# A change to a kernel

A Trainium2 kernel in raw Bass. Each change is traced through the code before it is run; then its result is given, and at the end why.

## The inputs

From the reference program:

~~~python
D_MODEL = 1024
BATCH = 1
SEQ = 256
DEPTH = 1
DEC_BATCH = 8
DEC_SEQ = 1
PAST_LEN = 2048
PAGE_SIZE = 128
N_BRANCH = 4
BR_WIDTH = D_MODEL // 2
N_GROUPS = 4
GROUP_CH = BR_WIDTH // N_GROUPS
CHUNK = 128
CONV_B_WIDTH = 3
POOL_WINDOWS = (2, 4, 8, 16)
POOL_STATE = max(POOL_WINDOWS) - 1
CONF_WIDTH = 31
N_EXPERTS = 64
TOP_K = 8
N_EXPERT_GROUPS = 8
TOPK_GROUPS = 4
D_EXPERT = D_MODEL // 4
D_SHARED = D_EXPERT
ROUTED_SCALE = 2.5
EPS = 1e-6
A_COLS = 2 * BR_WIDTH
B_COLS = 3 * BR_WIDTH
C_COLS = BR_WIDTH
D_COLS = 2 * BR_WIDTH
G_COLS = N_BRANCH * D_MODEL
IN_COLS = A_COLS + B_COLS + C_COLS + D_COLS + G_COLS
IN_SPLITS = (A_COLS, A_COLS + B_COLS, A_COLS + B_COLS + C_COLS, A_COLS + B_COLS + C_COLS + D_COLS)
kernel_name = "hybrid_gated_conv_pool_chunkmlp_moe_decoder_step"
~~~

The reference program's inputs, by name, type and shape:

~~~text
x_prompt: float32 [1, 256, 1024]
x_sample: float32 [8, 1, 1024]
state_conv: float32 [1, 8, 2, 512]
state_pool: float32 [1, 8, 15, 512]
state_conf: float32 [1, 8, 30, 512]
c_prompt: float32 [1, 1024]
c_sample: float32 [8, 1024]
ada_w: float32 [1, 1024, 6144]
ada_b: float32 [1, 6144]
norm1_g: float32 [1, 1024]
norm2_g: float32 [1, 1024]
w_in: float32 [1, 1024, 8192]
sgu_ln_g: float32 [1, 512]
sgu_ln_b: float32 [1, 512]
sgu_w: float32 [1, 4, 128, 128]
sgu_b: float32 [1, 4, 128]
conv_w: float32 [1, 3, 512]
pool_w: float32 [1, 4, 128, 128]
pool_scale: float32 [1, 512]
conf_w: float32 [1, 31, 512]
conf_b: float32 [1, 512]
conf_ln_g: float32 [1, 512]
conf_ln_b: float32 [1, 512]
w_branch: float32 [1, 4, 512, 1024]
w_out: float32 [1, 1024, 1024]
router_w: float32 [1, 1024, 64]
router_bias: float32 [1, 64]
e_gate: float32 [1, 64, 1024, 256]
e_up: float32 [1, 64, 1024, 256]
e_down: float32 [1, 64, 256, 1024]
s_gate: float32 [1, 1024, 256]
s_up: float32 [1, 1024, 256]
s_down: float32 [1, 256, 1024]
final_g: float32 [1024]
~~~

## The kernel

This version passes the check below. Parts that the changes do not touch are left out, as marked.

~~~python
from contextlib import ExitStack
import numpy as np
import concourse.bass as bass
from concourse import mybir
F32 = mybir.dt.float32
F32R = mybir.dt.float32r
I32 = mybir.dt.int32
BF16 = mybir.dt.bfloat16
ALU = mybir.AluOpType
ACT = mybir.ActivationFunctionType
AX = mybir.AxisListType
P = 128
D = 1024
# ... lines 14 to 17 left out
NS = 8
TOK = SEQ + NS
TILES = [(0, P), (P, P), (2 * P, NS)]
NC_ROWS = NS + 1
HC, HP, HF = 2, 15, 30
NE = 64
NG = 8
# ... lines 25 to 28 left out
BLK = 512
# ... lines 30 to 48 left out
FINAL_ORDER = (2, 0, 1)
# ... lines 50 to 105 left out
UNROLL = 4
# ... lines 107 to 109 left out
FIXED = 2
GROUPS = NE // UNROLL - 1
LIGHT_GROUPS = 2
FULL_GROUPS = GROUPS - LIGHT_GROUPS
# ... lines 114 to 116 left out
LARGE = FIXED + FULL_GROUPS
OVER_QUARTER = LARGE + FULL_GROUPS + 2 * LIGHT_GROUPS + 1
# ... lines 119 to 125 stand in the diff
SAMPLE_TILE = 32
SLOTF = 2 * KT * FE + 2 * D
LISTC = 6
TOK_HI = 256
def bass_decoder_step(nc, x_prompt, x_sample, state_conv, state_pool, state_conf, c_prompt, c_sample,
# ... lines 131 to 136 left out
    with ExitStack() as ctx:
        def sb(name, shape, dt=F32):
            return ctx.enter_context(nc.sbuf_tensor(name, shape, dt))
        twins = {}
        def sb_twin(name, shape):
            t = sb(name, shape)
            at = nc.sbuf_base - 4 * int(np.prod(shape[1:]))
            twins[name] = nc.alloc_sbuf_tensor_at(name + "_r", shape, F32R, offset=at)
            return t
        def as_r(ap):
            return bass.AP(tensor=twins[ap.tensor.name], offset=ap.offset, ap=ap.ap)
        def sem(name):
            return ctx.enter_context(nc.semaphore(name))
        psum = ctx.enter_context(nc.psum_tensor("psum", [P, NBANK, 512], F32))
# ... lines 151 to 170 left out
        poolH = take(CT * NS * HP).rearrange("p (c s h) -> p c s h", c=CT, h=HP)
        confH = take(CT * NS * HF).rearrange("p (c s h) -> p c s h", c=CT, h=HF)
# ... lines 173 to 179 stand in the diff
        mid = sb_twin("mid", [P, 5 * D + 64])
        AT_V = CT * TOK
# ... lines 182 to 187 left out
        ada_room = [rooms[:, a * KT * BLK:(a + 1) * KT * BLK] for a in range(3)] + [early[:, 0:KT * BLK], mid[:, AT_V:AT_V + KT * BLK]]
# ... lines 189 to 235 left out
        idx = sb("idx", [P, UNROLL, 1], I32)
        scatter_row = sb("scatter_row", [P, UNROLL, 1], I32)
        gcol = sb("gcol", [P, UNROLL, 1])
        token_of = sb("token_of", [P, 2])
# ... lines 240 to 256 left out
        token_order = in_mid(TOK)
# ... lines 258 to 275 left out
        to_token = hTf[:, 1536:1536 + 2 * TOK].rearrange("p (a t) -> p a t", a=2)
# ... lines 277 to 279 left out
        rest = slot_gate[:, :, 0, :]
        sh_silu = mTf[:, 0:2 * TOK].rearrange("p (j t) -> p j t", j=2)
# ... lines 282 to 287 stand in the diff
        bank_full = [sem(f"bank_full{b}") for b in range(NBANK)]
        bank_free = [sem(f"bank_free{b}") for b in range(NBANK)]
# ... lines 290 to 296 stand in the diff
                   x_norm h_split v_ready ws_ready ld_param pooled_ready g2_rows dconv_ready sq_ready
                   y_split m_split sel_ready h_raw oh_ready list_done shared_taken act_ready
# ... lines 299 to 301 left out
                   silu_ready x_silu fin_red fin_sq dve_chain ld_mod sg_used  xgt_act xgt_dve actT_ready sort_in sort_rank job_ready ld_prow x_shift""".split()
        S = {n: sem(n) for n in names}
# ... lines 304 to 318 left out
        def rows_of(i, t, n, a, b):
            return mod[0:n, i * D + a:i * D + b] if t == 2 else bc[0:n, i, a:b]
        def need(eng, sem_, value):
            if not isinstance(value, int) or value > 0:
                eng.wait_ge(sem_, value)
# ... lines 324 to 349 left out
        def rows_used(i, j):
            if isinstance(i, int) and i == 0:
                return ROWS_OF_FIRST_JOB[j]
            return (ROWS_OF_LIGHT_JOB if isinstance(i, int) and i <= LIGHT_GROUPS else ROWS_OF_JOB)[j]
# ... lines 354 to 359 stand in the diff
        up_v = e_up[0].rearrange("e (p k) f -> e p (k f)", k=KT)
        down_v = e_down[0].rearrange("e (p j) n -> e p (j n)", j=2)
# ... lines 362 to 365 left out
        def extra_passes(eng, longest, step, prepare=None, finish=None):
            with eng.If(longest > CAP):
                if prepare:
                    prepare()
                for r in range(1, ROUNDS):
                    with eng.Fori(0, NE) as e:
                        step(r, e, NE * (r - 1) + e)
                if finish:
                    finish()
        def rows_of_last(j):
            n = rows_used(LAST, j)
            return slice(LAST_ROWS_AT[j], LAST_ROWS_AT[j] + n)
        block = ctx.enter_context(nc.Block())
        @block.sync
        def _(sp):
# ... lines 381 to 436 left out
            sp.dma_start(sh_dn, s_down[0].rearrange("(p j) n -> p j n", j=2)).then_inc(S["sh_down_load"], 16)
# ... lines 438 to 450 left out
            sp.wait_ge(S["h2_stored"], 3 * 16)
# ... lines 452 to 461 left out
            def reload(i, s):
                n = UNROLL * i + s
                e = expert_of(i, s)
                sp.wait_ge(S["up_done"], n - 3)
                load_gate_up(e, s)
                pi, ps = (i if s else i - 1), (s - 1) % UNROLL
# ... lines 468 to 470 left out
                sp.wait_ge(S["down_done"], 2 * (n - 4))
# ... lines 472 to 478 left out
            sp.wait_ge(S["down_done"], 2 * (NE - 4))
            load_down(final, UNROLL - 1)
            def extra(r, job, n):
                sp.wait_ge(S["x_xt"], n + 1)
                e = sp.value_load(order_i[0:1, bass.ds(job, 1)], min_val=0, max_val=NE - 1)
                for at, view in ((0, gate_v), (2048, up_v), (4096, down_v)):
                    sp.dma_start(wexp[:, 0, at:at + 2048], view[bass.ds(e, 1)].rearrange("e p n -> (e p) n")).then_inc(S["x_w"], 16)
            def load_added():
                sp.wait_ge(S["x_sc"], 16 * NE * (ROUNDS - 1))
                for t, (t0, n) in enumerate(TILES):
                    sp.dma_start(fin_extra[0:n, t], y_odd[t0:t0 + n]).then_inc(S["x_fin"], 16)
            sp.wait_ge(S["down_done"], 2 * NE)
            extra_passes(sp, longest_list(sp), extra, finish=load_added)
            for m, t in enumerate(FINAL_ORDER):
                t0, n = TILES[t]
                sp.wait_ge(S["fin_ready"], m + 1)
                dst = y_sample[:, 0, :] if t == 2 else y_prompt[0, t0:t0 + n, :]
                sp.dma_start(dst, x_sb[0:n, t, :]).then_inc(S["out_done"], 16)
            sp.wait_ge(S["out_done"], 3 * 16)
        @block.gpsimd
        def _(pool):
# ... lines 500 to 506 left out
            g.affine_select(out=ident[:], in_=ident[:], compare_op=ALU.not_equal, fill=1.0, base=0,
                            pattern=[[-1, P]], channel_multiplier=1).then_inc(S["consts"], 1)
# ... lines 509 to 515 left out
            g.affine_select(out=lower[:], in_=lower[:], compare_op=ALU.is_ge, fill=0.0, base=-1,
                            pattern=[[1, P]], channel_multiplier=-1)
            g.affine_select(out=trig[:], in_=trig[:], compare_op=ALU.is_ge, fill=0.0, base=-1,
                            pattern=[[1, NG], [-1, NG]], channel_multiplier=0)
            g.affine_select(out=valid[:], in_=valid[:], compare_op=ALU.is_ge, fill=0.0, base=TOK - 1,
                            pattern=[[-P, 3]], channel_multiplier=-1)
            g.iota(iota_i, pattern=[[1, 16]], base=0, channel_multiplier=0)
            g.iota(order_large_i.rearrange("p (a b m l) -> p a b m l", a=2, b=2, m=8), pattern=[[8, 2], [64, 2], [1, 8], [16, 4]],
                   base=0, channel_multiplier=0)
            g.iota(order_half_i, pattern=[[1, 16], [16, 4]], base=0, channel_multiplier=0)
            g.iota(order_quarter_i, pattern=[[0, 2], [1, 16], [16, 2]], base=0, channel_multiplier=0)
            g.iota(tokid_i[:], pattern=[[P, 3]], base=0, channel_multiplier=1)
            g.iota(expert_i, pattern=[[0, P]], base=0, channel_multiplier=1)
            g.iota(key_bias_i, pattern=[[-1, NE]], base=NE - 1, channel_multiplier=0)
            g.iota(rank_of_job_i[:, 0:FIXED], pattern=[[1, FIXED]], base=0, channel_multiplier=0)
# ... lines 531 to 537 stand in the diff
            g.memset(to_job[:], 0.0)
            g.memset(gluP[:, :, 0:HF], 0.0)
            g.memset(zcP[:, :, 0:HP], 0.0)
# ... lines 541 to 546 left out
            g.affine_select(out=wsr, in_=wsr, compare_op=ALU.is_ge, fill=0.0, base=0,
                            pattern=[[0, CT], [-1, P]], channel_multiplier=1).then_inc(S["wg_masked"], 1)
# ... lines 549 to 567 left out
            for m, t in enumerate(MIX_ORDER):
                t0, n = TILES[t]
                pool.wait_ge(S["h2_ready"], m + 1)
                g.dma_start(h_table[t0:t0 + n], xn[0:n, t, :]).then_inc(S["h2_stored"], 16)
            pool.wait_ge(S["h2_stored"], 3 * 16)
# ... lines 573 to 575 left out
            def gather(i, j):
                e = UNROLL * i + j
                pool.wait_ge(S["lst_ready"], e + 1)
                need(pool, S["xt_done"], e - 3)
                pool.sem_inc(S["dma_may_go"], 1)
                n = rows_used(i, j)
                g.indirect_dma_start(out=xg[j][0:n], out_offset=None, in_=h_table,
                                     in_offset=bass.IndirectOffsetOnAxis(ap=idx[0:n, j, 0:1].bitcast(mybir.dt.uint32), axis=0),
                                     bounds_check=last_token, oob_is_err=False).then_inc(gathered[j], 16)
# ... lines 585 to 591 stand in the diff
                n = rows_used(i, j)
                g.indirect_dma_start(out=y_even, out_offset=bass.IndirectOffsetOnAxis(ap=scatter_row[0:n, j, :].bitcast(mybir.dt.uint32), axis=0),
                                     in_=y_rows[0:n, j % 2, :], in_offset=None,
                                     bounds_check=last_token, oob_is_err=False, compute_op=ALU.add).then_inc(S["scattered"], 16)
# ... lines 596 to 599 left out
            g.dma_start(fing, final_g.rearrange("(a d) -> a d", a=1).to_broadcast([P, D])).then_inc(S["ld_fin"], 16)
            await_full(pool, ("shared_up", 1))
# ... lines 602 to 616 stand in the diff
            pool.wait_ge(S["up_done"], UNROLL * LAST + 2)
            for t in FINAL_ORDER:
                t0, n = TILES[t]
                g.dma_start(fin_y[0:n, t], y_even[t0:t0 + n]).then_inc(fin_ld[t], 16)
            def extra(r, e, n):
                pool.wait_ge(S["x_idx"], n + 1)
                pool.sem_inc(S["dma_may_go"], 1)
                g.indirect_dma_start(out=xg[0], out_offset=None, in_=h_table,
                                     in_offset=bass.IndirectOffsetOnAxis(ap=idx[:, 0, 0:1].bitcast(mybir.dt.uint32), axis=0),
# ... lines 626 to 628 left out
                g.indirect_dma_start(out=y_odd, out_offset=bass.IndirectOffsetOnAxis(ap=idx[:, 0, 0:1].bitcast(mybir.dt.uint32), axis=0),
# ... lines 630 to 637 left out
        def _(pe):
            mm = nc.tensor.matmul
# ... lines 640 to 645 left out
            def parts(kind, j, h, q=None):
                u = kind, j, h
                pe.wait_ge(S["w_lo"], 2 * SPLIT_AT[u] + (2 if q is None else q + 1))
# ... lines 649 to 782 left out
            def turn_h(t):
                t0, n = TILES[t]
                pe.wait_ge(S["h2_ready"], MIX_ORDER.index(t) + 1)
# ... lines 786 to 790 left out
            for t, j in MIX_JOBS:
                t0, n = TILES[t]
# ... lines 793 to 805 left out
            def logits(out, t, ks):
                t0, n = TILES[t]
# ... lines 808 to 862 left out
            def token_list(i, j):
# ... lines 864 to 869 left out
                for t in range(3):
                    rhs = (tab_job if sorted_ else tab)[:, t, :, :].rearrange("p e c -> p (e c)")
                    rhs = rhs[:, c * e:c * e + c] if isinstance(e, int) else rhs[:, bass.ds(c * e, c)]
                    last = mm(psum[0:n, LIST_BANK, 0:c], hot[:, j % 2, t, 0:n], rhs, start=(t == 0), stop=(t == 2))
# ... lines 874 to 884 left out
            def shared_down(m):
                t, h = divmod(m, 2)
                t0, n = TILES[t]
                pe.wait_ge(S["sh_down_load"], 16)
                for f in range(2):
                    last = mm(psum[0:n, 2, :], sh_actT[:, f, t0:t0 + n], sh_dn[:, f, h * BLK:(h + 1) * BLK], start=(f == 0), stop=(f == 1))
                last.then_inc(S["shared_done"], 1)
# ... lines 892 to 897 stand in the diff
                need(pe, S["xgt_act"], e)
                need(pe, S["xgt_dve"], e)
# ... lines 900 to 902 left out
            def up(i, j, ks):
                e = UNROLL * i + j
                x, w = xgT[j % 2], w_gu[j]
                if ks[0] == 0:
                    pe.wait_ge(S["xgt_act"], e + 1)
                    pe.wait_ge(S["xgt_dve"], e + 1)
                    pe.wait_ge(gu_full[j], 32 * (i + 1))
                    need(pe, S["act_ready"], e - 1)
                for k in ks:
                    if rows_used(i, j) == QUARTER:
                        for q in range(4):
                            last = mm(psum[q * QUARTER:(q + 1) * QUARTER, j % 2, 0:P], x[:, k, 0:QUARTER], w[:, k, 1 - q // 2, q % 2:FE:2],
# ... lines 915 to 920 left out
                if ks[-1] == KT - 1:
                    last.then_inc(S["up_done"], 1)
# ... lines 923 to 932 left out
            def down(i, j):
# ... lines 934 to 938 left out
                if rows_used(i, j) == QUARTER:
                    need(pe, S["ys_dve"], e)
                    for f in range(2):
                        for q in range(4):
                            last = mm(psum[q * QUARTER:(q + 1) * QUARTER, 3 + q // 2, 0:FE], a[:, f, 0:QUARTER], w[:, f, q * FE:(q + 1) * FE],
                                      start=(f == 0), stop=(f == 1), tile_position=(0, q * QUARTER))
                            if f and q % 2:
                                last.then_inc(S["down_done"], 1)
                elif rows_used(i, j) == CAP:
                    for h in range(2):
                        if h:
                            need(pe, S["ys_dve"], e)
                        for f in range(2):
                            last = mm(psum[:, 3 + h, :], a[:, f, :], w[:, f, h * BLK:(h + 1) * BLK], start=(f == 0), stop=(f == 1))
                        last.then_inc(S["down_done"], 1)
                else:
                    need(pe, S["ys_dve"], e)
                    for f in range(2):
                        left = mm(psum[HALF:CAP, 3, :], a[:, f, 0:HALF], w[:, f, 0:BLK], start=(f == 0), stop=(f == 1), tile_position=(0, HALF))
                        if f:
                            left.then_inc(S["down_done"], 1)
                        right = mm(psum[0:HALF, 4, :], a[:, f, 0:HALF], w[:, f, BLK:], start=(f == 0), stop=(f == 1), tile_position=(0, 0))
                    right.then_inc(S["down_done"], 1)
            def last_sum(a, t, h, first=False):
                t0, n = TILES[t]
                out = psum[SAMPLE_TILE * h:SAMPLE_TILE * h + n, SAMPLE_BANK, :] if t == 2 else psum[:, LAST_BANKS[t][h], :]
# ... lines 965 to 976 stand in the diff
                    last_sum(0, 0, h, first=True)
                pe.wait_ge(S["lst_ready"], NE)
                for h in range(2):
                    last_sum(0, 2, h, first=True)
            def last_sums():
                pe.wait_ge(S["act_ready"], NE - 1)
                last_sum(0, 1, 0, first=True)
                turn_act(LAST, UNROLL - 1)
                down(LAST, UNROLL - 1)
                pe.wait_ge(S["act_ready"], NE)
                last_sum(0, 1, 1, first=True)
                pe.wait_ge(fin_ld[2], 16)
                for h in range(2):
# ... lines 990 to 996 stand in the diff
            def body(i, first=False, last=False):
                for j in range(UNROLL):
                    prev = not (first and j == 0)
                    pi, pj = (i if j else i - 1), (j - 1) % UNROLL
                    up(i, j, range(4))
                    if prev:
                        if shared_piece_at(pi, pj) is not None:
                            pe.wait_ge(S["shared_taken"], shared_piece_at(pi, pj) + 1)
                        turn_act(pi, pj)
                    else:
                        token_list(0, 2)
                    up(i, j, range(4, KT))
                    if not prev:
                        token_list(0, 3)
                    if not (last and j == UNROLL - 1):
                        turn_rows(i if j < 3 else i + 1, (j + 1) % UNROLL)
                    if prev:
                        down(pi, pj)
                    if not last:
# ... lines 1016 to 1029 stand in the diff
            last_sums()
            def extra(r, e, n):
                pe.wait_ge(S["x_oh"], n + 1)
                for t in range(3):
                    rhs = tab_job[:, t, :, :].rearrange("p e c -> p (e c)")[:, bass.ds(LISTC * e, LISTC)]
                    last = mm(psum[:, LIST_BANK, 0:LISTC], oh_job[:, 0, t, :], rhs, start=(t == 0), stop=(t == 2))
# ... lines 1036 to 1039 left out
                last.then_inc(S["x_xt"], 1)
                pe.wait_ge(S["x_xgt"], n + 1)
                pe.wait_ge(S["x_w"], 48 * n + 48)
                for k in range(KT):
                    last = mm(psum[:, 0, :], xgT[0][:, k, :], w_gu[0][:, k], start=(k == 0), stop=(k == KT - 1))
# ... lines 1045 to 1056 left out
        def _(ac):
# ... lines 1058 to 1064 left out
            F = nc.scalar.activation
# ... lines 1066 to 1069 left out
            F(crow[:, :], crow[:, :], ACT.Silu).then_inc(S["c_silu"], 1)
# ... lines 1071 to 1075 left out
            def row_norm(src_sem, value, done):
# ... lines 1077 to 1080 left out
                F(st[:, :, 1], st[:, :, 0], ACT.Sqrt, scale=1.0 / D, bias=epsc[:, 0:1]).then_inc(done, 1)
# ... lines 1082 to 1084 left out
            def split_until(end):
                for m in range(n_split[0], min(end, 2 * len(SPLIT))):
# ... lines 1087 to 1098 left out
                    F(as_r(high(u, q)), low(u, q), ACT.Copy).then_inc(S["w_hi"], 1)
# ... lines 1100 to 1102 left out
            def h_high(k):
                ac.wait_ge(S["h_prompt"], k + 1)
                ac.wait_ge(S["h_ready"], k + 1)
                F(as_r(hT_hi[:, k, :]), hT[:, k, :], ACT.Copy).then_inc(S["h_hi"], 1)
# ... lines 1107 to 1111 left out
            for half in range(2):
                ac.wait_ge(S["g1_ready"], half + 1)
                for k in range(4 * half, 4 * half + 4):
                    await_freed(ac, ("hT", k))
                    F(hT[:, k, 0:SEQ], hT[:, k, 0:SEQ], ACT.Identity, scale=G1[:, k, NS:NC_ROWS], bias=S1[:, k, NS:NC_ROWS]).then_inc(S["h_prompt"], 1)
# ... lines 1117 to 1135 left out
            for c in range(CT):
                while_pe_on("win", 6, c // 2, c % 2)
                if c == 1:
                    ac.wait_ge(S["v_mean"], 1)
                    F(st[:, :, 6], st[:, :, 5], ACT.Sqrt, bias=epsc[:, 0:1]).then_inc(S["v_std"], 1)
# ... lines 1141 to 1152 left out
            def split_y(n, k):
# ... lines 1154 to 1161 left out
                F(as_r(y_hi), ybr[:, k], ACT.Copy).then_inc(S["y_hi_ready"], 1)
            def merged_high(q):
                ac.wait_ge(S["mrg_ready"], q + 1)
                F(as_r(m_hi[:, 2 * q:2 * q + 2, :]), mT[:, 2 * q:2 * q + 2, :], ACT.Copy).then_inc(S["m_hi_ready"], 1)
            for n, k in enumerate(BR_ORDER):
                if n < 3:
                    split_y(n, k)
                else:
                    await_freed(ac, "cmean")
                    F(tmpT[:, :, :], dcv[:, :, :], ACT.Square).then_inc(S["sq_ready"], 1)
                for d in range(KT):
# ... lines 1173 to 1180 left out
                    if n == 3 and d == 3:
                        ac.wait_ge(S["dn_ready"], 1)
                        for c in range(CT):
                            F(ybr[:, 3, c, :], dcv[:, c, :], ACT.Silu, scale=col(c, R_CLNG), bias=col(c, R_CLNB)).then_inc(S["yd_ready"], 1)
# ... lines 1185 to 1191 left out
            def h2_out(t):
                t0, n = TILES[t]
# ... lines 1194 to 1196 left out
            for m, t in enumerate(MIX_ORDER):
                t0, n = TILES[t]
                ac.wait_ge(S["x2_ready"], X2_AT[t])
                link(F(squares[0:n, :], x_sb[0:n, t, :], ACT.Square, accum_out=st[0:n, t, 0:1]))
                F(st[0:n, t, 1:2], st[0:n, t, 0:1], ACT.Sqrt, scale=1.0 / D, bias=epsc[0:n, 0:1]).then_inc(S["x2_sq"], 1)
# ... lines 1202 to 1216 left out
            def rows_out(i, j):
# ... lines 1218 to 1220 left out
                need(ac, S["up_done"], e - 1)
                F(xgT[j % 2][:, 0:4, 0:n], psum[:, 5, :].rearrange("p (k c) -> p k c", k=4)[:, :, 0:n], ACT.Copy).then_inc(S["xgt_act"], 1)
            def act_out(i, j):
# ... lines 1224 to 1226 left out
                need(ac, S["down_done"], 2 * e - 2)
                at = HALF if n == QUARTER else 2 * P
                F(actT[:, j % 2, :, 0:n], psum[:, 2, 0:at].rearrange("p (h c) -> p h c", h=2)[:, :, 0:n], ACT.Copy).then_inc(S["actT_ready"], 1)
            def gate_out(i, j):
# ... lines 1231 to 1233 left out
                ac.wait_ge(S["up_done"], e + 1)
                need(ac, S["act_ready"], e - 1)
                F(silu[0:n, j % 2, 0:width], psum[CAP - n:CAP, j % 2, 0:width], ACT.Silu).then_inc(S["silu_ready"], 1)
            def y_out(i, j):
# ... lines 1238 to 1244 stand in the diff
                    last.then_inc(S["ys_act"], 1)
                    return
                F(y_rows[0:n, j % 2, 0:BLK], psum[CAP - n:CAP, 3, :], ACT.Copy).then_inc(S["ys_act"], 1)
            def raw_out(j):
# ... lines 1249 to 1254 stand in the diff
                            last.then_inc(S["bank3_copied"], 1)
                            ac.wait_ge(S["down_done"], 2 * e + 2)
                            ac.wait_ge(S["bank4_gated"], j + 1)
                        last = F(raw_rows[rows, a, q * FE:(q + 1) * FE], psum[q * n:(q + 1) * n, 3 + q // 2, 0:FE], ACT.Copy)
                else:
                    F(raw_rows[rows, a, 0:BLK], psum[CAP - n:CAP, 3, :], ACT.Copy).then_inc(S["bank3_copied"], 1)
                    ac.wait_ge(S["down_done"], 2 * e + 2)
                    ac.wait_ge(S["bank4_gated"], j + 1)
                    last = F(raw_rows[rows, a, BLK:D], psum[0:n, 4, :], ACT.Copy)
                last.then_inc(S["ys_act"], 1)
            def body(i, first=False, last=False):
                for j in range(UNROLL):
                    prev = not (first and j == 0)
                    pi, pj = (i if j else i - 1), (j - 1) % UNROLL
                    if prev:
                        act_out(pi, pj)
                    gate_out(i, j)
                    if not (last and j == UNROLL - 1):
                        rows_out(i if j < 3 else i + 1, (j + 1) % UNROLL)
                    if last and j:
                        raw_out(pj)
                    elif prev:
                        y_out(pi, pj)
            await_full(ac, ("shared_up", 1))
# ... lines 1279 to 1287 stand in the diff
            act_out(LAST, UNROLL - 1)
            raw_out(UNROLL - 1)
            def extra(r, e, n):
                ac.wait_ge(S["x_gu"], n + 1)
                F(silu[:, 0, :], psum[:, 0, 0:FE], ACT.Silu).then_inc(S["x_silu"], 1)
                ac.wait_ge(S["x_tact"], n + 1)
                F(actT[:, 0], psum[:, 2, 0:2 * P].rearrange("p (h c) -> p h c", h=2), ACT.Copy).then_inc(S["x_actT"], 1)
            extra_passes(ac, longest, extra, finish=lambda: ac.wait_ge(S["x_added"], 1))
            F(sqrt_first[:], epsc[:], ACT.Sqrt)
            for m, t in enumerate(FINAL_ORDER):
                n = TILES[t][1]
                ac.wait_ge(S["fin_red"], m + 1)
                link(F(xn[0:n, t, :], x_sb[0:n, t, :], ACT.Square, accum_out=st[0:n, t, 0:1]))
                F(st[0:n, t, 1:2], st[0:n, t, 0:1], ACT.Sqrt, scale=1.0 / D, bias=epsc[0:n, 0:1]).then_inc(S["fin_sq"], 1)
        @block.vector
        def _(ve):
# ... lines 1304 to 1332 left out
            def lows_until(end):
                for m in range(n_low[0], min(end, 2 * len(SPLIT))):
                    u, q = SPLIT[m // 2], m % 2
                    ve.wait_ge(S["w_hi"], m + 1)
                    V.tensor_tensor(as_r(low(u, q)), low(u, q), as_r(high(u, q)).bitcast(F32), ALU.subtract).then_inc(S["w_lo"], 1)
# ... lines 1338 to 1357 left out
            def h_low(k):
                ve.wait_ge(S["h_hi"], k + 1)
                V.tensor_tensor(as_r(hT[:, k, :]), hT[:, k, :], as_r(hT_hi[:, k, :]).bitcast(F32), ALU.subtract).then_inc(S["h_split"], 1)
# ... lines 1361 to 1367 left out
            for t, (t0, n) in enumerate(TILES):
                V.tensor_scalar(xn[0:n, t, :], x_sb[0:n, t, :], st[0:n, t, 2:3], None, ALU.mult).then_inc(S["x_norm"], 1)
# ... lines 1370 to 1422 left out
            def pooled(c):
# ... lines 1424 to 1442 left out
                V.scalar_tensor_tensor(ybr[:, 2, c, SEQ:], part, 1.0 / win, new, ALU.mult, ALU.subtract).then_inc(S["pooled_ready"], 1)
# ... lines 1444 to 1523 left out
            def merged_low(q):
                d = 2 * q
                ve.wait_ge(S["m_hi_ready"], q + 1)
                V.tensor_tensor(as_r(mT[:, d:d + 2, :]), mT[:, d:d + 2, :], as_r(m_hi[:, d:d + 2, :]).bitcast(F32), ALU.subtract).then_inc(S["m_split"], 2)
# ... lines 1528 to 1532 left out
            for n, k in enumerate(BR_ORDER):
# ... lines 1534 to 1536 left out
                for d in range(KT):
# ... lines 1538 to 1540 left out
                    if d == (5 if n == 3 else 2):
                        ve.wait_ge(S["y_hi_ready"], n + 1)
                        V.tensor_tensor(as_r(ybr[:, k]), ybr[:, k], as_r(y_hi).bitcast(F32), ALU.subtract).then_inc(S["y_split"], 1)
# ... lines 1544 to 1585 left out
            for t, j in MIX_JOBS:
                t0, n = TILES[t]
# ... lines 1588 to 1592 left out
                V.tensor_tensor(x_sb[0:n, t, a], x_sb[0:n, t, a], xn[0:n, t, a], ALU.add).then_inc(S["x2_ready"], 1)
# ... lines 1594 to 1599 left out
                V.scalar_tensor_tensor(xn[0:n, t, :], xn[0:n, t, :], st[0:n, t, 2:3], rows_of(1, t, n, 0, D), ALU.mult, ALU.add).then_inc(S["h2_ready"], 1)
# ... lines 1601 to 1654 left out
            def one_hot(i, j):
# ... lines 1656 to 1658 left out
                at, hot = (posm, oh) if isinstance(i, int) and i == 0 and j < FIXED else (posm_job, oh_job)
                need(ve, S["list_done"], e - 1)
                for t in range(3):
                    p = at[:, t, e:e + 1] if isinstance(e, int) else at[:, t, bass.ds(e, 1)]
                    last = V.tensor_scalar(hot[:, j % 2, t, 0:n], order[:], p, None, ALU.is_equal)
                last.then_inc(S["oh_ready"], 1)
            def list_out(i, j):
                e = UNROLL * i + j
                ve.wait_ge(S["list_done"], e + 1)
                need(ve, S["scatter_row_ready"], e - 3)
                need(ve, S["act_ready"], e - 3)
                n = slots_of(i, j)
                b = psum[0:n, LIST_BANK, :]
                if isinstance(i, int) and i == 0 and j < FIXED:
                    V.tensor_scalar(idx[0:n, j, :], b[:, 0:1], BIG, None, ALU.add)
                    V.tensor_copy(gcol[0:n, j, :], b[:, 1:2]).then_inc(S["lst_ready"], 1)
                else:
                    V.tensor_scalar(idx[0:n, j, :], b[:, 0:1], b[:, 1:2], BIG, ALU.add, ALU.add)
                    V.tensor_scalar(gcol[0:n, j, :], b[:, 2:3], b[:, 3:4], b[:, 4:5], ALU.add, ALU.add).then_inc(S["lst_ready"], 1)
# ... lines 1678 to 1684 stand in the diff
                e = UNROLL * i + j
                n = rows_used(i, j)
                ve.wait_ge(S["xt_done"], e + 1)
                need(ve, S["up_done"], e - 1)
                V.tensor_copy(xgT[j % 2][:, 4:8, 0:n], psum[:, 6, :].rearrange("p (k c) -> p k c", k=4)[:, :, 0:n]).then_inc(S["xgt_dve"], 1)
            def rows_beyond():
                for rows, places in ((HALF, LARGE), (QUARTER, OVER_QUARTER)):
# ... lines 1692 to 1696 left out
            def gated(i, j):
                e = UNROLL * i + j
                ve.wait_ge(S["silu_ready"], e + 1)
                need(ve, S["tact_done"], e - 1)
# ... lines 1701 to 1703 left out
                V.scalar_tensor_tensor(act[0:n, j % 2, 0:width], b, gcol[0:n, j, :], silu[0:n, j % 2, 0:width],
                                       ALU.mult, ALU.mult).then_inc(S["act_ready"], 1)
# ... lines 1706 to 1712 stand in the diff
                        last = V.tensor_copy(y_rows[0:n, j % 2, q * FE:(q + 1) * FE], psum[q * n:(q + 1) * n, 4, 0:FE])
                    last.then_inc(S["ys_dve"], 1)
                    return
                V.tensor_copy(y_rows[0:n, j % 2, BLK:2 * BLK], psum[0:n, 4, :]).then_inc(S["ys_dve"], 1)
            def gated_out(j):
# ... lines 1718 to 1724 stand in the diff
                    for q in (2, 3):
                        last = gate(q * FE, (q + 1) * FE, q * n, 4)
                else:
                    last = gate(BLK, D, 0, 4)
                last.then_inc(S["bank4_gated"], 1)
                ve.wait_ge(S["bank3_copied"], j + 1)
                if n == QUARTER:
                    for q in (0, 1):
                        last = gate(q * FE, (q + 1) * FE, q * n, 3)
# ... lines 1734 to 1739 stand in the diff
                for j in range(1, UNROLL):
                    rows = rows_of_last(j)
                    at = rows.start % HALF
                    last = V.tensor_copy(token_of[rows, 1:2], idx[at:at + rows_used(LAST, j), j, :])
                link(last)
                for a in range(2):
                    V.tensor_scalar(to_token[:, a, :], token_order, token_of[:, a:a + 1], None, ALU.is_equal).then_inc(S["to_token_ready"], 1)
            def add_table(t):
                n = TILES[t][1]
                ve.wait_ge(fin_ld[t], 16)
                link(V.tensor_tensor(fin_y[0:n, t], fin_y[0:n, t], rows_of(3, t, n, 0, D), ALU.mult))
                mark(V.tensor_tensor(x_sb[0:n, t, :], x_sb[0:n, t, :], fin_y[0:n, t], ALU.add))
            def rank_jobs():
# ... lines 1753 to 1756 left out
                for a in range(2):
                    h = slice(a * NE, (a + 1) * NE)
# ... lines 1759 to 1774 left out
            def sort_out():
# ... lines 1776 to 1778 left out
                free(V.tensor_tensor(rest, b[:, :, 1, :], tab_job[:, :, :, 2], ALU.subtract), "sort")
                await_freed(ve, "sort")
                link(V.tensor_copy(tab_job[:, :, :, 3], rest))
                link(V.tensor_tensor(rest, rest, tab_job[:, :, :, 3], ALU.subtract))
                V.tensor_copy(tab_job[:, :, :, 4], rest).then_inc(S["job_ready"], 1)
                ve.wait_ge(S["job_ready"], 1)
            def body(i, first=False, last=False):
                for j in range(UNROLL):
                    prev = not (first and j == 0)
                    pi, pj = (i if j else i - 1), (j - 1) % UNROLL
                    if not last:
                        one_hot(i + 1, j)
                    if not last:
# ... lines 1792 to 1797 stand in the diff
                    if last and j:
                        gated_out(pj)
                    elif prev:
                        y_out(pi, pj)
                    if not last:
# ... lines 1803 to 1808 stand in the diff
                    if first and j == UNROLL - 1:
                        rows_beyond()
            def take_shared(m):
                t, h = divmod(m, 2)
                n, a = TILES[t][1], slice(h * BLK, (h + 1) * BLK)
                if m == 0:
                    ve.wait_ge(S["rows_spread"], 4 * 16)
                ve.wait_ge(S["shared_done"], m + 1)
                V.tensor_tensor(sh_part[0:n], psum[0:n, 2, :], rows_of(3, t, n, a.start, a.stop), ALU.mult).then_inc(S["shared_taken"], 1)
                ve.wait_ge(S["shared_taken"], m + 1)
                link(V.tensor_tensor(x_sb[0:n, t, a], x_sb[0:n, t, a], sh_part[0:n], ALU.add))
# ... lines 1820 to 1838 left out
            one_hot(0, 3)
            list_out(0, 2)
# ... lines 1841 to 1852 stand in the diff
            def shift_smaller():
                for j in range(FIXED, UNROLL):
# ... lines 1855 to 1861 left out
            def extra(r, e, n):
                for t in range(3):
                    last = V.tensor_scalar(oh_job[:, 0, t, :], row_order[0][:], posm_job[:, t, bass.ds(e, 1)], float(-CAP * r), ALU.subtract, ALU.is_equal)
# ... lines 1865 to 1867 left out
                V.tensor_scalar(idx[:, 0, :], b[:, 0:1], b[:, 1:2], BIG, ALU.add, ALU.add)
                V.tensor_scalar(gcol[:, 0, :], b[:, 2:3], b[:, 3:4], b[:, 4:5], ALU.add, ALU.add).then_inc(S["x_idx"], 1)
                ve.wait_ge(S["x_xt"], n + 1)
# ... lines 1871 to 1876 left out
            def add_extra():
                ve.wait_ge(S["x_fin"], 3 * 16)
                for t, (t0, n) in enumerate(TILES):
                    V.tensor_tensor(fin_extra[0:n, t], fin_extra[0:n, t], rows_of(3, t, n, 0, D), ALU.mult).then_inc(S["x_gated"], 1)
                    ve.wait_ge(S["x_gated"], t + 1)
                    last = V.tensor_tensor(x_sb[0:n, t, :], x_sb[0:n, t, :], fin_extra[0:n, t], ALU.add)
                last.then_inc(S["x_added"], 1)
                ve.wait_ge(S["x_added"], 1)
            ve.wait_ge(S["dve_chain"], n_chain[0])
            for m, t in enumerate(FINAL_ORDER):
                n = TILES[t][1]
                for h in range(2):
                    a = slice(h * BLK, (h + 1) * BLK)
                    ve.wait_ge(S["last_sum"], 2 * m + h + 1)
# ... lines 1891 to 1902 left out
            for m, t in enumerate(FINAL_ORDER):
# ... lines 1904 to 1906 left out
                V.scalar_tensor_tensor(x_sb[0:n, t, :], x_sb[0:n, t, :], st[0:n, t, 2:3], fing[0:n, :], ALU.mult, ALU.mult).then_inc(S["fin_ready"], 1)
# ... lines 1908 to 1931 left out
~~~

## The check

Each version is built for the chip and then run in the instruction-level simulator with its race detector on. The run must end, and the outputs must be finite and agree with the reference within bounds. A version can fail by a data race, a semaphore race, a deadlock, NaN or inf, wrong values, a read of memory that it has not written, or a refusal by the build. The simulator fills memory that was never written with NaN and refuses most reads of bytes that still belong to an earlier tile.

## Change 1, to the kernel above

~~~diff
--- before.py
+++ after.py
@@ -119,7 +119,10 @@
 SHARED_FROM = 3
 RANK_SCALE = float(1 << 20)
 LAST = NE // UNROLL - 1
-SCATTERED = NE - UNROLL
+SUMS_FROM = SHARED_FROM + 2
+SUMMED = LAST - SUMS_FROM
+SCATTERED = NE - UNROLL - SUMMED
+SUM_STEPS = 12
 LAST_ROWS_AT = (0, 0, HALF, QUARTER)
 LAST_BANKS = ((5, 6), (0, 1))
 SAMPLE_BANK = LIST_BANK
@@ -173,7 +176,7 @@
         x_sb = sb("x_sb", [P, 3, D])
         xn = sb_twin("xn", [P, 3, D])
         hT = sb_twin("hT", [P, KT, TOK])
-        mod_room = sb("mod_room", [P, 4 * D])
+        mod_room = sb_twin("mod_room", [P, 4 * D])
         mod = mod_room[0:NC_ROWS, :]
         bc = sb("bc", [P, 4, D])
         mT = sb_twin("mT", [P, KT, TOK])
@@ -282,6 +285,7 @@
         sh_actT = bc[:, 0, 0:2 * TOK].rearrange("p (j t) -> p j t", j=2)
         sh_part = mod_room[:, 2 * D:2 * D + BLK]
         sh_dn = mod_room[:, 0:2 * D].rearrange("p (j n) -> p j n", j=2)
+        y_high, y_low = mod_room[:, 0:D], mod_room[:, D:2 * D]
         raw_rows = mod_room[:, 0:2 * D].rearrange("p (a d) -> p a d", a=2)
         fing = bc[:, 1, :]
         oh = bc[:, 1, 0:6 * P].rearrange("p (b t c) -> p b t c", b=2, t=3)
@@ -290,7 +294,7 @@
         ring_full = [sem(f"ring_full{s}") for s in range(RING)]
         ada_full = [sem(f"ada_full{s}") for s in range(4)]
         names = """cnt_ready ld_c ya_ready v_stored row_out rows_spread sh_load ld_mod2 consts tables_zero x2_sq
-                   sh_down_load h2_stored up_done down_done shared_done x_xt x_w tokens_in to_token_ready bank3_copied bank4_gated last_sum x_fin x_gated x_added
+                   sh_down_load h2_stored up_done down_done shared_done x_xt x_w tokens_in to_token_ready bank3_copied bank4_gated y_high_ready sum_full sum_chain token_step last_sum x_fin x_gated x_added
                    fin_ready out_done pool_chain ld_stage wg_masked states_done w_hi w_lo h2_ready
                    lst_ready xt_done dma_may_go scatter_row_ready ys_act ys_dve x2_ready
                    ld_fin x_idx x_gat x_y x_sc scattered st_stored c_silu
@@ -354,6 +358,17 @@
         def shared_piece_at(i, j):
             m = UNROLL * (i - SHARED_FROM) + j if isinstance(i, int) else -1
             return m if 0 <= m < 6 else None
+        def is_summed(i, j):
+            return j == 0 and not (isinstance(i, int) and (i < SUMS_FROM or i == LAST))
+        def scattered_before(i, j, back=0):
+            i, j = (i, j - back) if j >= back else (i - 1, j - back + UNROLL)
+            if isinstance(i, int) and i < SUMS_FROM:
+                return max(UNROLL * i + j, 0)
+            if isinstance(i, int) and i == LAST:
+                return SCATTERED
+            return UNROLL * SUMS_FROM + (UNROLL - 1) * (i - SUMS_FROM) + max(j - 1, 0)
+        def sums_before(i):
+            return i - SUMS_FROM
         def slots_of(i, j):
             return max(rows_used(i, j), HALF)
         gate_v = e_gate[0].rearrange("e (p k) f -> e p (k f)", k=KT)
@@ -531,7 +546,8 @@
             g.iota(rank_of_job_i[:, FIXED:UNROLL], pattern=[[OVER_QUARTER - NE, UNROLL - FIXED]], base=NE - 1, channel_multiplier=0)
             ranks = rank_of_job_i[:, UNROLL:].rearrange("p (i j) -> p i j", j=UNROLL)
             light, full_ = ranks[:, 0:LIGHT_GROUPS, :], ranks[:, LIGHT_GROUPS:, :]
-            g.iota(full_[:, :, 0:4:2], pattern=[[1, FULL_GROUPS], [FULL_GROUPS, 2]], base=FIXED, channel_multiplier=0)
+            g.iota(full_[:, :, 0], pattern=[[-1, FULL_GROUPS]], base=LARGE - 1, channel_multiplier=0)
+            g.iota(full_[:, :, 2], pattern=[[1, FULL_GROUPS]], base=LARGE, channel_multiplier=0)
             g.iota(light[:, :, 1:4:2], pattern=[[2, LIGHT_GROUPS], [1, 2]], base=LARGE + FULL_GROUPS, channel_multiplier=0)
             g.iota(full_[:, :, 1:4:2], pattern=[[2, FULL_GROUPS], [1, 2]], base=OVER_QUARTER, channel_multiplier=0)
             g.iota(light[:, :, 0:4:2], pattern=[[2, LIGHT_GROUPS], [1, 2]], base=OVER_QUARTER + 2 * FULL_GROUPS, channel_multiplier=0)
@@ -585,7 +601,7 @@
             def scatter(i, j):
                 e = UNROLL * i + j
                 pool.wait_ge(S["scatter_row_ready"], e + 1)
-                need(pool, S["scattered"], 16 * e)
+                need(pool, S["scattered"], 16 * scattered_before(i, j))
                 pool.wait_ge(S["ys_act"], e + 1)
                 pool.wait_ge(S["ys_dve"], e + 1)
                 pool.sem_inc(S["dma_may_go"], 1)
@@ -602,15 +618,16 @@
             g.iota(token_order.bitcast(I32), pattern=[[1, TOK]], base=0, channel_multiplier=0).then_inc(S["tokens_in"], 1)
             def body(i, first=False, last=False):
                 for j in range(UNROLL):
-                    if not (first and j == 0) and not (last and j):
-                        scatter(i if j else i - 1, (j - 1) % UNROLL)
+                    pi, pj = (i if j else i - 1), (j - 1) % UNROLL
+                    if not (first and j == 0) and not (last and j) and not is_summed(pi, pj):
+                        scatter(pi, pj)
                     if not last:
                         gather(i + 1, j)
             body(0, first=True)
             body(1)
-            for i in range(2, SHARED_FROM + 2):
+            for i in range(2, SUMS_FROM + 1):
                 body(i)
-            with pool.Fori(SHARED_FROM + 2, NE // UNROLL - 1) as i:
+            with pool.Fori(SUMS_FROM + 1, LAST) as i:
                 body(i)
             body(NE // UNROLL - 1, last=True)
             pool.wait_ge(S["scattered"], 16 * SCATTERED)
@@ -892,6 +909,9 @@
             for b in range(NBANK - 1):
                 uses = len([1 for name in JOBS if bank_of(name)[0] == b])
                 pe.wait_ge(bank_free[b], uses)
+            def sums_taken(i, steps):
+                if not (isinstance(i, int) and i < SUMS_FROM):
+                    need(pe, S["sum_chain"], SUM_STEPS * sums_before(i) + steps)
             def turn_rows(i, j):
                 e = UNROLL * i + j
                 pe.wait_ge(gathered[j], 16 * (i + 1))
@@ -965,12 +985,34 @@
                 y = raw_rows if t == 2 else y_rows
                 return mm(out, to_token[:, a, t0:t0 + n], y[:, a, h * BLK:(h + 1) * BLK], start=first, stop=(a == 1),
                           tile_position=(0, SAMPLE_TILE * h if t == 2 else 0))
+            def sum_rows(i, t):
+                t0, n = TILES[t]
+                for h in range(2):
+                    for y in (y_high, y_low):
+                        last = mm(psum[0:n, 5 + h, :], as_r(to_token[:, 0, t0:t0 + n]), as_r(y[:, h * BLK:(h + 1) * BLK]),
+                                  start=(y is y_high), stop=(y is y_low))
+                last.then_inc(S["sum_full"], 1)
+            def sums_of_large(i, j):
+                e = UNROLL * i + j
+                if j == 2:
+                    pe.wait_ge(S["xgt_act"], e + 2)
+                    pe.wait_ge(S["xgt_dve"], e + 2)
+                    sum_rows(i, 0)
+                if j == 3:
+                    pe.wait_ge(S["xgt_act"], e + 2)
+                    pe.wait_ge(S["xgt_dve"], e + 2)
+                    sum_rows(i, 1)
+            def sums_of_samples(i):
+                pe.wait_ge(S["to_token_ready"], sums_before(i) + 1)
+                pe.wait_ge(S["ys_act"], UNROLL * i + 1)
+                pe.wait_ge(S["ys_dve"], UNROLL * i + 1)
+                sum_rows(i, 2)
             def rows_ready(jobs):
                 pe.wait_ge(S["ys_act"], jobs)
                 pe.wait_ge(S["ys_dve"], jobs)
             def first_sums_of_large():
                 rows_ready(UNROLL * LAST + 1)
-                pe.wait_ge(S["to_token_ready"], 1)
+                pe.wait_ge(S["to_token_ready"], SUMMED + 1)
                 pe.wait_ge(S["xgt_act"], NE)
                 pe.wait_ge(S["xgt_dve"], NE)
                 for h in range(2):
@@ -990,7 +1032,7 @@
                     mm(psum[SAMPLE_TILE * h:SAMPLE_TILE * h + NS, SAMPLE_BANK, :], ident[0:NS, 0:NS], fin_y[0:NS, 2, h * BLK:(h + 1) * BLK],
                        start=False, stop=False, tile_position=(0, SAMPLE_TILE * h))
                 rows_ready(NE)
-                pe.wait_ge(S["to_token_ready"], 2)
+                pe.wait_ge(S["to_token_ready"], SUMMED + 2)
                 for t in FINAL_ORDER:
                     for h in range(2):
                         last_sum(1, t, h).then_inc(S["last_sum"], 1)
@@ -1016,14 +1058,16 @@
                         token_list(i + 1, j)
                     if shared_piece_at(i, j) is not None:
                         shared_down(shared_piece_at(i, j))
+                    if is_summed(i, 0):
+                        sums_of_large(i, j)
                     if last and j == 2:
                         first_sums_of_large()
             turn_rows(0, 0)
             body(0, first=True)
             body(1)
-            for i in range(2, SHARED_FROM + 2):
+            for i in range(2, SUMS_FROM + 1):
                 body(i)
-            with pe.Fori(SHARED_FROM + 2, NE // UNROLL - 1) as i:
+            with pe.Fori(SUMS_FROM + 1, LAST) as i:
                 body(i)
             longest = longest_list(pe)
             body(LAST, last=True)
@@ -1238,7 +1282,17 @@
                 e = UNROLL * i + j
                 n = rows_used(i, j)
                 ac.wait_ge(S["down_done"], 2 * e + 1)
-                need(ac, S["scattered"], 16 * (e - 1))
+                if is_summed(i, j):
+                    need(ac, S["sum_full"], 3 * sums_before(i))
+                    for h in range(2):
+                        if h:
+                            ac.wait_ge(S["down_done"], 2 * e + 2)
+                        last = F(as_r(y_high[:, h * BLK:(h + 1) * BLK]), psum[:, 3 + h, :], ACT.Copy)
+                        if h == 0:
+                            last.then_inc(S["y_high_ready"], 1)
+                    last.then_inc(S["ys_act"], 1)
+                    return
+                need(ac, S["scattered"], 16 * scattered_before(i, j, 1))
                 if n == QUARTER:
                     for q in range(2):
                         last = F(y_rows[0:n, j % 2, q * FE:(q + 1) * FE], psum[q * n:(q + 1) * n, 3, 0:FE], ACT.Copy)
@@ -1249,6 +1303,8 @@
                 e = UNROLL * LAST + j
                 n, a, rows = rows_used(LAST, j), min(j, 1), rows_of_last(j)
                 ac.wait_ge(S["down_done"], 2 * e + 1)
+                if j == 0:
+                    ac.wait_ge(S["sum_full"], 3 * SUMMED)
                 if n == QUARTER:
                     for q in range(4):
                         if q == 2:
@@ -1279,9 +1335,9 @@
             rows_out(0, 0)
             body(0, first=True)
             body(1)
-            for i in range(2, SHARED_FROM + 2):
+            for i in range(2, SUMS_FROM + 1):
                 body(i)
-            with ac.Fori(SHARED_FROM + 2, NE // UNROLL - 1) as i:
+            with ac.Fori(SUMS_FROM + 1, LAST) as i:
                 body(i)
             longest = longest_list(ac)
             body(LAST, last=True)
@@ -1678,7 +1734,7 @@
             def keep_scatter_row(i, j):
                 e = UNROLL * i + j
                 ve.wait_ge(S["lst_ready"], e + 1)
-                need(ve, S["scattered"], 16 * (e - 3))
+                need(ve, S["scattered"], 16 * scattered_before(i, j, 3))
                 n = rows_used(i, j)
                 V.tensor_copy(scatter_row[0:n, j, :], idx[0:n, j, :]).then_inc(S["scatter_row_ready"], 1)
             def rows_out(i, j):
@@ -1706,7 +1762,17 @@
             def y_out(i, j):
                 e = UNROLL * i + j
                 ve.wait_ge(S["down_done"], 2 * e + 2)
-                need(ve, S["scattered"], 16 * (e - 1))
+                if is_summed(i, j):
+                    for h in range(2):
+                        if h == 0:
+                            ve.wait_ge(S["y_high_ready"], sums_before(i) + 1)
+                        else:
+                            ve.wait_ge(S["ys_act"], e + 1)
+                        a = slice(h * BLK, (h + 1) * BLK)
+                        last = V.tensor_tensor(as_r(y_low[:, a]), psum[:, 3 + h, :], as_r(y_high[:, a]).bitcast(F32), ALU.subtract)
+                    last.then_inc(S["ys_dve"], 1)
+                    return
+                need(ve, S["scattered"], 16 * scattered_before(i, j, 1))
                 n = rows_used(i, j)
                 if n == QUARTER:
                     for q in (2, 3):
@@ -1718,7 +1784,7 @@
                 e = UNROLL * LAST + j
                 n, a, rows = rows_used(LAST, j), min(j, 1), rows_of_last(j)
                 ve.wait_ge(S["down_done"], 2 * e + 2)
-                ve.wait_ge(S["scattered"], 16 * min(e - 1, SCATTERED))
+                ve.wait_ge(S["scattered"], 16 * (SCATTERED if j else scattered_before(LAST, 0, 1)))
                 def gate(c0, c1, p0, bank):
                     return V.tensor_tensor(y_rows[rows, a, c0:c1], psum[p0:p0 + n, bank, 0:c1 - c0], bc[p0:p0 + n, 3, c0:c1], ALU.mult)
                 if n == QUARTER:
@@ -1734,6 +1800,21 @@
                 else:
                     last = gate(0, BLK, CAP - n, 3)
                 last.then_inc(S["ys_dve"], 1)
+            def large_to_tokens(i):
+                V.tensor_copy(token_of[:, 0:1], idx[:, 0, :]).then_inc(S["token_step"], 1)
+                ve.wait_ge(S["token_step"], sums_before(i) + 1)
+                V.tensor_scalar(as_r(to_token[:, 0, :]), token_order, token_of[:, 0:1], None, ALU.is_equal).then_inc(S["to_token_ready"], 1)
+            def add_sums(i, t):
+                n = TILES[t][1]
+                m = FINAL_ORDER.index(t)
+                step = SUM_STEPS * sums_before(i) + 4 * m
+                ve.wait_ge(S["sum_full"], 3 * sums_before(i) + m + 1)
+                for h in range(2):
+                    a = slice(h * BLK, (h + 1) * BLK)
+                    V.tensor_tensor(sh_part[0:n], psum[0:n, 5 + h, :], rows_of(3, t, n, a.start, a.stop), ALU.mult).then_inc(S["sum_chain"], 1)
+                    ve.wait_ge(S["sum_chain"], step + 2 * h + 1)
+                    V.tensor_tensor(x_sb[0:n, t, a], x_sb[0:n, t, a], sh_part[0:n], ALU.add).then_inc(S["sum_chain"], 1)
+                    ve.wait_ge(S["sum_chain"], step + 2 * h + 2)
             def rows_to_tokens():
                 ve.wait_ge(S["lst_ready"], NE)
                 V.tensor_copy(token_of[:, 0:1], idx[:, 0, :])
@@ -1792,6 +1873,10 @@
                         keep_scatter_row(i, j)
                     elif j == 0:
                         rows_to_tokens()
+                    if is_summed(i, j):
+                        large_to_tokens(i)
+                    if is_summed(i, 0) and j == 2:
+                        add_sums(i, 2)
                     gated(i, j)
                     if not (last and j == UNROLL - 1):
                         rows_out(i if j < 3 else i + 1, (j + 1) % UNROLL)
@@ -1803,6 +1888,8 @@
                         list_out(i + 1, j)
                     if shared_piece_at(i, j) is not None:
                         take_shared(shared_piece_at(i, j))
+                    if is_summed(i, 0) and j > 1:
+                        add_sums(i, j - 2)
                     if last and j == 2:
                         add_table(0)
                         add_table(1)
@@ -1841,12 +1928,12 @@
             list_out(0, 3)
             body(0, first=True)
             body(1)
-            for i in range(2, SHARED_FROM + 2):
-                body(i)
-            with ve.Fori(SHARED_FROM + 2, NE // UNROLL - 1) as i:
-                body(i)
             ve.wait_ge(S["tokens_in"], 1)
             link(V.tensor_copy(token_order, token_order.bitcast(I32)))
+            for i in range(2, SUMS_FROM + 1):
+                body(i)
+            with ve.Fori(SUMS_FROM + 1, LAST) as i:
+                body(i)
             longest = longest_list(ve)
             body(LAST, last=True)
             gated_out(UNROLL - 1)
~~~

### Trace

1. Hunks in diff order.
- Constants: SUMS_FROM = 5, SUMMED = 15 - 5 = 10, SCATTERED = 64 - 4 - 10 = 50, SUM_STEPS = 12.
- `mod_room` gets an F32R twin; `y_high` and `y_low` are its columns 0:D and D:2D, sharing bytes with `sh_dn` and `raw_rows`.
- New semaphores y_high_ready, sum_full, sum_chain, token_step.
- Helpers is_summed, scattered_before, sums_before.
- Iota of the job ranks, split for j = 0 (descending) and j = 2.
- Pool: scatter count changed; summed jobs skip their scatter; static groups run to 5, Fori from 6.
- PE: new functions sums_taken, sum_rows (banks 5 and 6), sums_of_large, sums_of_samples; to_token_ready waits raised by SUMMED; a call of sums_of_large in body.
- ACT: y_out writes `y_high` for a summed job; raw_out(0) waits on sum_full.
- DVE: y_out writes `y_low`; scattered counts; large_to_tokens; add_sums; calls of them in body; the `token_order` conversion is moved before group 2.

2. Are the scatter counts right? scattered_before(i, j) is 4i + j below group 5, and 20 + 3(i - 5) + max(j - 1, 0) from there. Group 5: j = 0 gives 20, j = 1 gives 20, j = 2 gives 21, j = 3 gives 22. Group 6, j = 0 gives 23. Group 14, j = 3 gives 49, and LAST gives 50 = SCATTERED. With `back=1`, job (6, 0) becomes (5, 3) and gives 22, the scatters through (5, 2). In gated_out, j = 0 takes scattered_before(15, 0, 1) = 49, the scatters through e = 58, the last user of y_rows slot 0; j above 0 takes 50. Pool issues 20 + 30 = 50, so its closing `16 * SCATTERED` is met. These counts agree.

3. Do the skipped scatters match the summed jobs? In pool body(5), j = 1 has (pi, pj) = (5, 0), and `not is_summed(pi, pj)` drops the scatter. In the Fori, j = 0 has (i - 1, 3), where j is not 0, so it scatters. keep_scatter_row still runs for each job before group LAST, so scatter_row_ready still climbs by 4 per group there and `need(ve, S["scatter_row_ready"], e - 3)` is met.

4. Iota: the j = 0 ranks are now 14 down to 2 over groups 3 to 15, the j = 2 ranks 15 to 27. The same rank set is covered, and j = 0 stays below LARGE. Each destination is [P, 13] against a pattern of 13 elements.

5. Does `y_high` overwrite live bytes of `sh_dn`? shared_down pieces 0 to 5 run on PE in groups 3 and 4 (m = 4(i - 3) + j). The first `y_high` write is at e = 20 after `ac.wait_ge(S["down_done"], 2 * e + 1)`, which comes from a PE matmul issued after those pieces. The Trainium skill's TensorE page states that MATMULs start and complete in program order, so the reads of `sh_dn` are over. `sh_part` lies at 2D and `rows_of(3, ...)` at 3D, apart from both halves.

6. Do ACT and DVE collide in banks 3 and 4 of a summed job? ACT reads bank 3 and raises y_high_ready; DVE reads bank 3 after it, while ACT reads bank 4 after down_done 2e + 2. DVE reads bank 4 only after `ve.wait_ge(S["ys_act"], e + 1)`. These are different banks each time. The next writer of bank 3 is down(i, 1); its printed quarter and half branches both do `need(pe, S["ys_dve"], e)`, which covers the new DVE read of bank 3.

7. large_to_tokens(5): token_step reaches 1, and the wait is for 0 + 1. `idx[:, 0, :]` was filled by list_out(5, 0) earlier on the same engine behind list_done. `token_order` was converted before group 2, after tokens_in. Other uses of `to_token`'s bytes stand in lines left out.

8. Now sum_full: who raises it, and who waits? The only increment is `last.then_inc(S["sum_full"], 1)` in sum_rows. sum_rows is called as `sum_rows(i, 0)` when j == 2, `sum_rows(i, 1)` when j == 3, and `sum_rows(i, 2)` inside sums_of_samples. The PE body adds only
`if is_summed(i, 0): sums_of_large(i, j)`.
Is sums_of_samples called anywhere? No added line calls it. The left-out lines are unchanged from a version in which the name did not exist, so none of them can call it. The line offset of the PE hunks at 990 and 1016 is 42 in both, so no net lines are added between them. The same holds for sums_taken: defined, never called. PE therefore issues two sums per group, where DVE expects three.

9. Group 5 by hand. DVE body(5), j = 0: large_to_tokens(5), gated, rows_out(5, 1), list_out(6, 0). At j = 1 nothing of the sums is waited on. At j = 2: one_hot(6, 2), keep_scatter_row(5, 2), then
`if is_summed(i, 0) and j == 2: add_sums(i, 2)`.
In add_sums, FINAL_ORDER.index(2) = 0, so the wait is `sum_full >= 3 * 0 + 0 + 1 = 1`. It stands before `gated(i, j)` and before `rows_out(i, 3)` of this trip.

10. Can PE bring sum_full to 1 by its t = 0 sum? PE at (5, 2) has e = 22. The call sums_of_large(5, 2) first does `pe.wait_ge(S["xgt_act"], e + 2)` and `pe.wait_ge(S["xgt_dve"], e + 2)`, that is 24. xgt_dve gains one per DVE rows_out; the 24th is for job 23, rows_out(5, 3), which DVE issues at j = 2 after add_sums(5, 2). DVE waits for sum_full 1, PE waits for xgt_dve 24, and each increment lies behind the other's wait. DVE's queue is strict FIFO by the Trainium skill's PSUM page, so rows_out cannot pass the wait. Nothing else raises either semaphore. This is a cycle on every schedule.

11. turn_rows would write banks 5 and 6 over sums that DVE may still be reading, with only the `gathered` and xgt waits before it. That would be a race, but no sum_rows is ever reached, since the cycle in step 10 stops PE at the first one. ACT's later `need(ac, S["sum_full"], 3 * sums_before(i))` would also never be met, as only 2 arrive per group.

12. Could another fault come before (5, 2)? The new accesses before that point include the write of `y_high` and `y_low` (steps 5 and 6), the `to_token` write, and the moved conversion; the printed lines order them. The F32R writes go through `as_r`, whose twin for `mod_room` is now made by sb_twin, and the twin for `hT` exists already. Operands sit in SBUF or in single PSUM banks, with at most one PSUM tensor per DVE instruction.

13. Weighing: the certain fault, met first, is the uncalled sums_of_samples, which leaves DVE's `add_sums(5, 2)` waiting for an increment that PE can give only after DVE moves on. The missing sums_taken is second and unreachable. The forecast is a deadlock in group 5.

Verdict before the run: it deadlocks (chance of passing: 2 in 100).

### Result

The version deadlocked.

~~~text
DeadlockException: Deadlock detected!
simulate(): machine quiescent with 17 timeline(s) still parked — deadlock:
  Core 0: PE waits for DVE, DVE waits for PE.
  The program has branches, so an instruction said to be still to come may never run.
  Core 0: PE is stuck at I-5561 (Matmult, kernel.py:992): xgt_dve (Sem226) is 23 and must be >= 24. DVE I-9134 (TensorCopy, kernel.py:1745) would add 1, but comes 7 instructions after I-9121, where DVE is stuck; 8 more instructions would add to it.
  Core 0: DVE is stuck at I-9121 (TensorTensor, kernel.py:1814): sum_full (Sem147) is 0
~~~

## Trying a fix

Steps 8 and 10 found this: PE stands at `xgt_dve` 23 of 24, DVE at `sum_full` 0, because `sums_of_samples` is never called. The repair must call it before `turn_rows(i, 3)` and, for step 11, call `sums_taken` before banks 5 and 6 are reused.

~~~diff
--- before.py
+++ after.py
@@ -1051,4 +1051,11 @@
                     if not prev:
                         token_list(0, 3)
+                    if j == 0:
+                        sums_taken(i, 0)
+                    if is_summed(i, 0) and j == 2:
+                        sums_of_samples(i)
+                        sums_taken(i, 4)
+                    if j == UNROLL - 1 and not last:
+                        sums_taken(i + 1, -4)
                     if not (last and j == UNROLL - 1):
                         turn_rows(i if j < 3 else i + 1, (j + 1) % UNROLL)
~~~

At trip 2, `up` has already waited for the earlier contents of banks 5 and 6, so the sample sum can write there and give DVE its count. The `sum_chain` waits are 4, 8 and 12 per group, each before the next `turn_rows`; LAST waits for 120, which ten groups supply. The remaining risk is a fault hidden until now in the F32R products, the reused bytes of `to_token` and `token_order`, or left-out lines; the ordering itself closes. Chance of passing: 85 in 100.

The patched version passed the check.

The run confirms that the deadlock is gone and the outputs pass; the patched version was not run on a chip. The patch cures the fault and gives up no part of the change. No run tested the `sums_taken` calls alone. Their counts 4, 8 and 12 also await each tile's last add into `x_sb`, which reads no bank; 3, 7 and 11 would cover the bank reads. By the printed waits, `sums_of_samples` could also stand before `turn_act` in the same trip.

## Why change 1 failed

A wait can end only if the increments that it needs come from instructions that can be reached before it ends. The rule comes from the code; the PSUM page adds that VectorE's queue is strict FIFO. Before the change DVE waited for no sum in these trips, so `rows_out` always came. A chip would hang too, because no instruction can raise `sum_full` until DVE's wait ends; this was not run.

The trace in hindsight. Step 10 decided it, on step 8's finding; both hold. Recounted: 50 scatters, 49 for `scattered_before(LAST, 0, 1)`, ranks 14 down to 2 and 15 to 27, offsets 42 and 42.

Step 11's second fault, the uncalled `sums_taken`, is absent from the patched version, which calls it for counts 0, 4 and 8 past 12 per group. Whether it would race was not run, and the bank writes of `turn_rows` are left out. Step 12's twin for `to_token` rests on the unprinted definition of `hTf`; the patched version passes with it. Step 12 also says that the printed lines order the `to_token` write and the moved conversion. That goes too far: other uses of `to_token`'s bytes stand in left-out lines, as step 7 says, and so does the definition of `in_mid`, from which `token_order` is taken.

To carry over. When a change adds producer and wait helpers for a new semaphore, find the call of each one, count increments per trip against the consumer's waits, and check that no producer that a wait needs itself waits on something the blocked consumer issues later.
